# A change to a kernel

A Trainium2 kernel in Tile. Each change is traced through the code before it is run; then its result is given, and at the end why.

## The inputs

From the reference program:

~~~python
D_MODEL = 2048
BATCH = 1
SEQ = 512
DEPTH = 1
N_MIXERS = 3
PLE_DIM = 256
D_FF = 4 * D_MODEL
CHUNK = 64
EPS = 1e-6
GLA_HEADS = 4
GLA_DK = D_MODEL // 2 // GLA_HEADS
GLA_DV = D_MODEL // GLA_HEADS
GLA_GATE_RANK = 16
GLA_GATE_NORM = 16.0
HGRN_EXPAND = 128
HGRN_HEADS = D_MODEL // HGRN_EXPAND
HGRN_DK = HGRN_EXPAND
HGRN_DV = D_MODEL // HGRN_HEADS
SSM_EXPAND = 2
SSM_DINNER = SSM_EXPAND * D_MODEL
SSM_HEADDIM = 64
SSM_HEADS = SSM_DINNER // SSM_HEADDIM
SSM_GROUPS = 8
SSM_STATE = 128
SSM_CONV = 4
SSM_CONV_DIM = SSM_DINNER + 2 * SSM_GROUPS * SSM_STATE
N_GLA = len(range(0, DEPTH, N_MIXERS))
N_HGRN = len(range(1, DEPTH, N_MIXERS))
N_SSM = len(range(2, DEPTH, N_MIXERS))
kernel_name = 'hybrid_gla_hgrn2_mamba2_trunk'
~~~

The reference program's inputs, by name, type and shape:

~~~text
x: float32 [1, 512, 2048]
p: float32 [1, 1, 512, 256]
norm_mix: float32 [1, 2048]
norm_mlp: float32 [1, 2048]
norm_ple: float32 [1, 2048]
norm_final: float32 [2048]
w_up: float32 [1, 2048, 8192]
w_down: float32 [1, 8192, 2048]
w_ple_proj: float32 [1, 256, 2048]
w_ple_gate: float32 [1, 2048, 2048]
gla_w_in: float32 [1, 2048, 6160]
gla_w_gk2: float32 [1, 16, 1024]
gla_b_gk: float32 [1, 1024]
gla_gn: float32 [1, 512]
gla_w_out: float32 [1, 2048, 2048]
hgrn_lb_logits: float32 [1, 2048]
hgrn_w_in: float32 [0, 2048, 8192]
hgrn_gn: float32 [0, 128]
hgrn_w_out: float32 [0, 2048, 2048]
ssm_w_in: float32 [0, 2048, 10304]
ssm_conv_w: float32 [0, 4, 6144]
ssm_conv_b: float32 [0, 6144]
ssm_dt_bias: float32 [0, 64]
ssm_a_log: float32 [0, 64]
ssm_d: float32 [0, 64]
ssm_norm: float32 [0, 4096]
ssm_w_out: float32 [0, 4096, 2048]
~~~

## The kernel

This version passes the check below. Parts that the changes do not touch are left out, as marked.

~~~python
from contextlib import ExitStack
import numpy as np
import concourse.bass as bass
import concourse.tile as tile
from concourse import mybir
from concourse._compat import with_exitstack
F32 = mybir.dt.float32
F32R = mybir.dt.float32r
U8 = mybir.dt.uint8
I32 = mybir.dt.int32
AF = mybir.ActivationFunctionType
ALU = mybir.AluOpType
P = 128
T = 512
D = 2048
DFF = 8192
NK = D // P
NTT = T // P
H = 4
DK = 256
DV = 512
RANK = 16
PLE = 256
EPS = 1e-6
QUARTERS = (16, 4, 1)
REGIONS = ((0, 96), (96, 160), (160, 192))
NKP = NK // 2
HT = T // 2
NG = DFF // 256
SLICES = (4, 3, 3, 3, 3)
PLAIN = (0, 3, 7)
_INS = [
# ... lines 33 to 35 left out
def shape_constants():
# ... lines 37 to 47 left out
    masks.append(np.tile(np.eye(P, dtype=np.float32), (1, NTT)))
    return ident, restart, np.ascontiguousarray(np.concatenate(masks, axis=1))
@with_exitstack
def trunk_kernel(ctx, tc, a, out):
    nc = tc.nc
    const = ctx.enter_context(tc.tile_pool(name="const", bufs=1))
    wpool = ctx.enter_context(tc.tile_pool(name="wpool", bufs=1))
    spool = ctx.enter_context(tc.tile_pool(name="spool", bufs=34))
    small = ctx.enter_context(tc.tile_pool(name="small", bufs=8))
    scope = ExitStack()
    acon = scope.enter_context(tc.tile_pool(name="acon", bufs=1))
    apool = scope.enter_context(tc.tile_pool(name="apool", bufs=2))
    mm = ctx.enter_context(tc.tile_pool(name="mm", bufs=6, space=bass.MemoryType.PSUM))
    at = ctx.enter_context(tc.tile_pool(name="at", bufs=2, space=bass.MemoryType.PSUM))
    dram = ctx.enter_context(tc.tile_pool(name="dram", bufs=1, space=bass.MemoryType.DRAM))
    def slot(shape, name, dtype=F32):
        return spool.tile(shape, dtype, tag="s", name=name)
    def tiny(shape, name):
        return small.tile(shape, F32, tag="tiny", name=name)
    def bank(name):
        return mm.tile([P, 512], F32, tag="mm", name=name)
    def abank(name):
        return at.tile([P, 512], F32, tag="at", name=name)
    ident = const.tile([P, P], F32, name="ident")
    nc.sync.dma_start(ident, a["c_ident"])
    ones = const.tile([P, P], F32, name="ones")
    nc.vector.memset(ones, 1.0)
    VOFF = {}
    vcols = const.tile([P, 64], F32, name="vcols")
    off = 0
    for n in ("norm_mix", "norm_mlp", "norm_ple", "gla_b_gk", "gla_gn"):
        VOFF[n] = off
        off += a[n].shape[1] // P
    vrows = [const.tile([n, P], F32, name=f"vrows{b}") for b, n in enumerate((16, off - 16))]
    for n in VOFF:
        k = a[n].shape[1] // P
        eng, dst = (nc.scalar, vrows[0]) if n == "norm_mix" else (nc.gpsimd, vrows[1][VOFF[n] - 16:VOFF[n] - 16 + k, :])
        eng.dma_start(dst, a[n].rearrange("o (k p) -> (o k) p", p=P))
    def vec_columns(b):
        n, o = ((16, 0), (off - 16, 16))[b]
        ps = bank(f"ps_vec{b}")
        nc.tensor.transpose(out=ps[:, :n], in_=vrows[b], identity=ident[:n, :n])
        nc.vector.tensor_copy(vcols[:, o:o + n], ps[:, :n])
    def vec(n, k):
        return vcols[:, VOFF[n] + k:VOFF[n] + k + 1]
    restart = acon.tile([P, T], F32, name="restart")
    masks = acon.tile([P, 384 * len(QUARTERS) + T], U8, name="masks")
    att_diag = acon.tile([P, T], F32, name="att_diag")
    warm = bank("ps_warm")
    for _ in range(9):
        nc.tensor.matmul(warm[:, :P], lhsT=ones, rhs=ones, start=True, stop=True)
    xT_d = dram.tile([NK, P, T], F32, name="xT_d")
    gated_d = dram.tile([NK, P, T], F32, name="gated_d")
    h_d = dram.tile([NKP, P, 2, T], F32, name="h_d")
    z_d = dram.tile([NG, P, 2, T], F32, name="z_d")
    pp_d = dram.tile([NTT, P, D], F32, name="pp_d")
    wpool.tile([P, 2048], F32, tag="raw", name="raw_size", bufs=3)
    def wtile(shape, tag, name, dtype=F32):
        return wpool.tile(shape, dtype, tag=tag, name=name, bufs={"raw": 3, "whi": 4, "wlo": 4, "ld": 2}[tag])
    def load_w(src, shape, name):
        raw = wtile(shape, "raw", f"raw_{name}")
        nc.sync.dma_start(raw, src)
        hi = wtile(shape, "whi", f"whi_{name}", F32R)
        nc.scalar.copy(hi, raw)
        lo = wtile(shape, "wlo", f"wlo_{name}", F32R)
        nc.vector.tensor_tensor(out=lo, in0=raw, in1=hi.bitcast(F32), op=ALU.subtract)
        return hi, lo
    def w_rows(w, k0, nk, c0, nc_):
        return w[k0 * P:(k0 + nk) * P, c0:c0 + nc_].rearrange("(k p) c -> p k c", p=P)
    def mm3(ps, wa, wb, first, last):
        nc.tensor.matmul(ps, lhsT=wa[0], rhs=wb[0], start=first, stop=False)
        nc.tensor.matmul(ps, lhsT=wa[0], rhs=wb[1], start=False, stop=False)
        nc.tensor.matmul(ps, lhsT=wa[1], rhs=wb[0], start=False, stop=last)
    def hl(t):
        return t[:, 0, :], t[:, 1, :]
    def step(bg):
        if bg is not None:
            next(bg, None)
    def proj_a(w, k0, xs, c0, ncols, evac, bg=None, name="pa"):
        n = len(xs)
        for g in range(ncols // 256):
            pss = [bank(f"ps_{name}{g}_{i}") for i in range(2)]
            for k4 in range(n // 4):
                hi, lo = load_w(w_rows(w, k0 + 4 * k4, 4, c0 + 256 * g, 256), [P, 4, 256], f"{name}{g}_{k4}")
                for kk in range(4):
                    k = 4 * k4 + kk
                    for i in range(2):
                        s = slice(i * P, (i + 1) * P)
                        mm3(pss[i], (hi[:, kk, s], lo[:, kk, s]), hl(xs[k]), k == 0, k == n - 1)
                step(bg)
            for i in range(2):
                evac(2 * g + i, pss[i])
    def proj_b(w, xs, c0, evac, bg=None, name="pb"):
        n = len(xs)
        pss = [bank(f"ps_{name}_{t}") for t in range(NTT)]
# ... lines 143 to 153 left out
    def rstd_of(ssum, n, w, name):
        ms = tiny([P, w], f"ms_{name}")
        nc.vector.tensor_scalar(out=ms, in0=ssum, scalar1=1.0 / n, scalar2=EPS, op0=ALU.mult, op1=ALU.add)
        hb = small.tile([P, w], I32, tag="tiny", name=f"hb_{name}")
# ... lines 158 to 169 left out
    def token_sums(sq, name):
        ps = abank(f"ps_ts_{name}")
        for t in range(NTT):
            nc.tensor.matmul(ps[:, t:t + 1], lhsT=sq[:, t * P:(t + 1) * P], rhs=ones[:, :1], start=True, stop=True)
        return ps[:, :NTT]
    def bcast(r, dst, name):
        dg = slot([P, NTT, P], f"dg_{name}")
        nc.vector.tensor_tensor(
            out=dg, in0=ident.unsqueeze(1).broadcast_to([P, NTT, P]),
            in1=r.unsqueeze(2).broadcast_to([P, NTT, P]), op=ALU.mult)
        ps = abank(f"ps_bc_{name}")
        nc.tensor.matmul(ps, lhsT=ones, rhs=dg.rearrange("p a b -> p (a b)"), start=True, stop=True)
        nc.scalar.copy(dst, ps)
    x2 = a["x"].rearrange("o t d -> (o t) d")
    w_in = a["gla_w_in"].rearrange("o k c -> (o k) c")
    rb = const.tile([P, T], F32, name="rb")
    rtok = const.tile([P, NTT], F32, name="rtok")
    rinv = const.tile([P, NTT], F32, name="rinv")
    ssq = const.tile([P, 8, NTT], F32, name="ssq")
    X = [None] * NK
    def load(shape, name):
        return wtile(shape, "ld", name)
    xc = [None] * (NK // 2)
    def x_load(cc):
        xc[cc] = slot([P, NTT, 256], f"x_{cc}")
        nc.sync.dma_start(xc[cc], x2[:, cc * 256:(cc + 1) * 256].rearrange("(j p) c -> p j c", p=P))
    def x_tile(k):
        ps = abank(f"ps_xT{k}")
        for j in range(NTT):
            nc.tensor.transpose(
                out=ps[:, j * P:(j + 1) * P], in_=xc[k // 2][:, j, (k % 2) * P:(k % 2 + 1) * P], identity=ident)
        if k == 0:
            vec_columns(0)
        xt = slot([P, 2, T], f"X_{k}", F32R)
        nc.scalar.activation(out=xt[:, 0, :], in_=ps, func=AF.Copy, scale=vec("norm_mix", k))
        nc.vector.scalar_tensor_tensor(
            out=xt[:, 1, :], in0=ps, scalar=vec("norm_mix", k), in1=xt[:, 0, :].bitcast(F32),
            op0=ALU.mult, op1=ALU.subtract)
        X[k] = xt
        raw = slot([P, T], f"xr_{k}")
        nc.vector.tensor_copy(raw, ps)
        nc.gpsimd.dma_start(xT_d[k], raw)
    def x_squares(cc):
        junk = slot([P, NTT, 256], f"xsq_{cc}")
        for j in range(NTT):
            nc.scalar.activation(
                out=junk[:, j, :], in_=xc[cc][:, j, :], func=AF.Square, accum_out=ssq[:, cc, j:j + 1])
# ... lines 217 to 221 left out
    def evac_q(h):
        q[h] = slot([P, 2, T], f"q_{h}")
        def f(i, ps):
            nc.vector.scalar_tensor_tensor(
                out=q[h][:, i, :], in0=ps, scalar=DK ** -0.5, in1=rb, op0=ALU.mult, op1=ALU.mult)
        return f
    def evac_k(h):
        k_[h] = slot([P, 2, T], f"k_{h}")
        def f(i, ps):
            nc.vector.tensor_tensor(out=k_[h][:, i, :], in0=ps, in1=rb, op=ALU.mult)
        return f
    ps_lr = bank("ps_lr")
    pss = [bank(f"ps_qk0_{i}") for i in range(4)]
    wqk = [None] * (NK // 4)
    def qk_weights(k4):
        wqk[k4] = [
            load_w(w_rows(w_in, 4 * k4, 4, 1024 * b, 256), [P, 4, 256], f"qk0_{b}_{k4}") for b in range(2)]
    def low_rank(k):
        wt = ws[k // 8][:, k % 8, :]
        if k:
            nc.tensor.matmul(ps_lr[:96, :], lhsT=wt[:, :96], rhs=X[k][:, 1, :], start=False, stop=False)
        nc.tensor.matmul(ps_lr, lhsT=wt, rhs=X[k][:, 0, :], start=k == 0, stop=k == NK - 1)
        if not k:
            nc.tensor.matmul(ps_lr[:96, :], lhsT=wt[:, :96], rhs=X[k][:, 1, :], start=False, stop=False)
    x_load(0)
    x_tile(0)
    qk_weights(0)
    x_tile(1)
    x_load(1)
    x_squares(0)
    ready = 2
    for k in range(NK):
        if k % 4 == 1 and k < NK - 3:
            qk_weights(k // 4 + 1)
        for i in range(4):
            hi, lo = wqk[k // 4][i // 2]
            s = slice((i % 2) * P, (i % 2 + 1) * P)
            mm3(pss[i], (hi[:, k % 4, s], lo[:, k % 4, s]), hl(X[k]), k == 0, k == NK - 1)
        if k == 0:
            vec_columns(1)
            lr_raw = slot([P, NK, RANK], "lr_raw")
            nc.scalar.dma_start(lr_raw, w_in[:, 6144:6160].rearrange("(k p) c -> p k c", p=P))
            ws = []
            for b in range(2):
                t = slot([P, NK // 2, P], f"lr_w{b}", F32R)
                nc.vector.memset(t.bitcast(F32), 0.0)
                nc.vector.tensor_copy(t, t.bitcast(F32))
                src = lr_raw[:, b * 8:(b + 1) * 8, :]
                for o in (0, 32, 64):
                    nc.scalar.copy(t[:, :, o:o + RANK], src)
                nc.vector.tensor_tensor(out=t[:, :, 96:96 + RANK], in0=src, in1=t[:, :, 0:RANK].bitcast(F32), op=ALU.subtract)
                ws.append(t)
        if k > 1:
            low_rank(k - 2)
        for _ in range(2):
            if ready < NK:
                if ready % 2 == 0 and ready // 2 + 1 < NK // 2:
                    x_load(ready // 2 + 1)
                x_tile(ready)
                if ready % 2:
                    x_squares(ready // 2)
                ready += 1
        if k == 2:
            w2_raw = slot([P, 1024], "w2_raw")
            nc.gpsimd.memset(w2_raw, 0.0)
            for b in (0, 32, 64, 96):
                nc.gpsimd.dma_start(w2_raw[b:b + RANK, :], a["gla_w_gk2"].rearrange("o r c -> (o r) c"))
            W2 = slot([P, 1024], "W2", F32R)
            nc.scalar.copy(W2, w2_raw)
            nc.vector.tensor_tensor(out=W2[64:96, :], in0=w2_raw[64:96, :], in1=W2[64:96, :].bitcast(F32), op=ALU.subtract)
            nc.gpsimd.dma_start(restart, a["c_restart"])
            nc.gpsimd.memset(att_diag, 0.0)
            nm = a["c_masks"].shape[1]
            for o in range(0, nm, 1024):
                w = min(1024, nm - o)
                mf = slot([P, w], f"mask_f{o}")
                nc.gpsimd.dma_start(mf, a["c_masks"][:, o:o + w])
                nc.gpsimd.tensor_copy(masks[:, o:o + w], mf)
        if k == NK - 4:
            ssum = tiny([P, NTT], "ssum_x")
            nc.vector.tensor_reduce(out=ssum, in_=ssq.rearrange("p c j -> p j c"), axis=mybir.AxisListType.X, op=ALU.add)
            r = rstd_of(ssum, D, NTT, "x")
            nc.vector.tensor_copy(rtok, r)
# ... lines 305 to 312 left out
    L = slot([P, T], "L", F32R)
# ... lines 314 to 340 left out
    AH = [None] * 3
    def scores(h):
# ... lines 343 to 356 left out
        ps = abank(f"ps_l64_{h}")
# ... lines 358 to 362 left out
        def put64():
            nc.vector.tensor_copy(
                att_diag.rearrange("p (j t) -> p j t", t=P)[:64, :, 64:],
                ps[:64, :256].rearrange("p (j t) -> p j t", t=64))
        def make(n):
# ... lines 368 to 379 left out
            qt = apool.tile([P, 2, NTT, 192], F32, tag="qt", name=f"qt_{h}_{n}")
            def region(i):
                a, b = REGIONS[i]
                return qt.rearrange("p d j x -> p (d j) x")[:, :, a:b].rearrange(
                    "p g (b f t) -> p g b f t", f=3 - i, t=n)
            def later(x, i):
                return x.rearrange("p d (g b f t) -> p (d g) b f t", g=NTT, f=4, t=n)[:, :, :, i + 1:, :]
# ... lines 387 to 394 left out
        def use(n, kt, qt):
            pss = [abank(f"ps_l{n}_{h}_{b}") for b in range(2)]
            for j in range(NTT):
                for d in range(2):
                    nc.tensor.matmul(
                        pss[j // 2][:, (j % 2) * 192:(j % 2 + 1) * 192], lhsT=kt[:, d, j * P:(j + 1) * P],
                        rhs=qt[:, d, j, :], start=d == 0, stop=d == 1)
            return pss
        def put(n, pss):
            m0 = 384 * QUARTERS.index(n)
            for b in range(2):
                for i, (x, y) in enumerate(REGIONS):
                    def cut(t):
                        return t.rearrange("p (g x) -> p g x", g=2)[:, :, x:y].rearrange(
                            "p g (b f t) -> p g b f t", f=3 - i, t=n)
                    nc.vector.copy_predicated(
                        out=att_diag[:, b * 256:(b + 1) * 256].rearrange(
                            "p (g b f t) -> p g b f t", g=2, f=4, t=n)[:, :, :, i + 1:, :],
                        mask=cut(masks[:, m0:m0 + 384]), data=cut(pss[b][:, :384]))
# ... lines 414 to 446 left out
        def off(dst, sj, t0, nt):
            for d in range(2):
                nc.tensor.matmul(
                    dst, lhsT=ek[:, d, sj * P:(sj + 1) * P], rhs=eq[:, d, t0 * P:(t0 + nt) * P],
                    start=d == 0, stop=d == 1)
# ... lines 452 to 473 left out
    G = [None] * H
    def evac_v(h):
        v[h] = [None] * NTT
        def f(t, ps):
            r = rtok[:, t:t + 1]
            if t == NTT - 1:
                vt = slot([P, DV], f"v_{h}_{t}")
                nc.scalar.activation(out=vt, in_=ps, func=AF.Copy, scale=r)
            else:
                vt = slot([P, 2, DV], f"v_{h}_{t}", F32R)
                nc.scalar.activation(out=vt[:, 0, :], in_=ps, func=AF.Copy, scale=r)
                nc.vector.scalar_tensor_tensor(
                    out=vt[:, 1, :], in0=ps, scalar=r, in1=vt[:, 0, :].bitcast(F32), op0=ALU.mult, op1=ALU.subtract)
            v[h][t] = vt
# ... lines 488 to 490 left out
        def f(i, ps):
            g = G[h][i // 2]
            nc.vector.tensor_tensor(out=g[:, i % 2, :], in0=ps, in1=rb, op=ALU.mult)
            if i % 2:
                sg = slot([P, 2, T], f"sg_{h}_{i // 2}")
                nc.scalar.activation(out=sg, in_=g, func=AF.Sigmoid)
                for b in range(2):
                    nc.vector.scalar_tensor_tensor(
                        out=g[:, b, :], in0=sg[:, b, :], scalar=vec("gla_gn", i - 1 + b), in1=g[:, b, :],
                        op0=ALU.mult, op1=ALU.mult)
        return f
    GH = [None] * NK
    def load_gated(i):
        raw = slot([P, T], f"gr_{i}")
        nc.gpsimd.dma_start(raw, gated_d[i])
        split_gated(i, raw)
    def split_gated(i, src):
        t = slot([P, 2, T], f"GH_{i}", F32R)
        nc.scalar.copy(t[:, 0, :], src)
        nc.vector.tensor_tensor(out=t[:, 1, :], in0=src, in1=t[:, 0, :].bitcast(F32), op=ALU.subtract)
        GH[i] = t
# ... lines 512 to 541 left out
    def chain(*gens):
        for g in gens:
            if g is not None:
                yield from g
    def drain(g):
        for _ in g:
            pass
    for h in range(H):
        if h:
# ... lines 551 to 554 left out
            bg = scores(h)
        else:
            bg = chain(decay(h), scores(h))
        proj_b(w_in, X, 2048 + 512 * h, evac_v(h), bg, f"v{h}")
# ... lines 559 to 561 left out
    for i in range(12):
        load_gated(i)
        step(bg)
    drain(bg)
    scope.close()
    mpool = ctx.enter_context(tc.tile_pool(name="mpool", bufs=1))
    def spare_tile(shape, name):
        return mpool.tile(shape, F32, tag="d", name=name)
    def temp(name):
        return spare_tile([P, T], name)
    def wide(name):
        return mpool.tile([P, 8, HT], F32, tag="w", name=name)
    acc2 = mpool.tile([P, T], F32, tag="acc2", name="acc2")
    def add_squares(src, name, first):
        if first:
            nc.scalar.activation(out=acc2, in_=src, func=AF.Square)
        else:
            sq = temp(f"sq_{name}")
            nc.scalar.activation(out=sq, in_=src, func=AF.Square)
            nc.vector.tensor_tensor(out=acc2, in0=acc2, in1=sq, op=ALU.add)
    S3, S1, R2, R4, A11, A12, A22 = range(7)
    spare = {}
    def operand_slots(kp, name):
        sums_ = [slot([P, 4, HT], f"{name}S{p}_{kp}", F32R) for p in range(2)]
        if kp % 2 == 0:
            b_ = [slot([P, 4, HT], f"{name}A{p}_{kp}", F32R) for p in range(2)]
            spare[name] = b_
            runs = [[(0, 3, b_[p][:, 0:3, :])] for p in range(2)]
        else:
            e = slot([P, 4, HT], f"{name}A_{kp}", F32R)
            b_ = spare[name]
            runs = [[(0, 2, e[:, 2 * p:2 * p + 2, :]), (2, 1, b_[p][:, 3:4, :])] for p in range(2)]
# ... lines 594 to 598 left out
    def operands(kp, u, d, name):
        sums_, runs, ops = operand_slots(kp, name)
        ub = u.rearrange("p k (h t) -> p (k h) t", h=2)
        nc.vector.tensor_tensor(out=d[:, 0:2, :], in0=ub[:, 0:2, :], in1=ub[:, 1:4:2, :], op=ALU.subtract)
        nc.vector.tensor_tensor(out=d[:, 2, :], in0=ub[:, 0, :], in1=d[:, 1, :], op=ALU.subtract)
        nc.vector.tensor_tensor(out=d[:, 3, :], in0=ub[:, 2, :], in1=d[:, 2, :], op=ALU.subtract)
        nc.scalar.copy(sums_[0], d)
        nc.vector.tensor_tensor(out=sums_[1], in0=d, in1=sums_[0].bitcast(F32), op=ALU.subtract)
        for (o, n, hi), (_, _, lo) in zip(*runs):
            for first, m, blk in ((0, 1, 0), (1, 1, 2), (2, 1, 3)) if n < 3 else ((0, 1, 0), (1, 2, 2)):
                if not o <= first < o + n:
                    continue
                src = ub[:, blk:blk + m, :]
                f = first - o
                nc.scalar.copy(hi[:, f:f + m, :], src)
                nc.vector.tensor_tensor(
                    out=lo[:, f:f + m, :], in0=src, in1=hi[:, f:f + m, :].bitcast(F32), op=ALU.subtract)
        return ops
    late = {}
    XOPS = [None] * NKP
    def evac_out(i, ps):
        kp = i // 2
        if i % 2 == 0:
            late["x"] = load([P, 2, T], f"xres_{kp}")
            nc.gpsimd.dma_start(late["x"], xT_d[i:i + 2].rearrange("k p t -> p k t"))
            if kp == 5:
                late["s"] = wtile([P, 2, 2, T], "raw", "u_late")
            if kp in (5, 6):
                late["u"] = late["s"][:, kp - 5, :, :]
            else:
                late["w"] = wide(f"u_{kp}")
                late["u"] = late["w"][:, 0:4, :].rearrange("p (a h) t -> p a (h t)", a=2)
            late[kp] = late["u"]
        h = late["x"][:, i % 2, :]
        nc.vector.tensor_tensor(out=h, in0=ps, in1=h, op=ALU.add)
        nc.vector.scalar_tensor_tensor(
            out=late["u"][:, i % 2, :], in0=h, scalar=vec("norm_mlp", i), in1=rb, op0=ALU.mult, op1=ALU.mult)
        add_squares(h, f"mlp_{i}", i == 0)
        if i % 2:
            nc.gpsimd.dma_start(h_d[kp], late["x"])
            if kp < 5:
                XOPS[kp] = operands(kp, late["u"], late["w"][:, 4:8, :], "X")
    w_out = a["gla_w_out"].rearrange("o k c -> (o k) c")
    proj_a(w_out, 0, GH, 0, D, evac_out, None, "wo")
    for kp in (5, 6, 7):
        XOPS[kp] = operands(kp, late[kp], late["w"][:, 4:8, :], "X")
    f2 = mpool.tile([P, T], F32, tag="f2", name="f2")
    g2 = mpool.tile([P, T], F32, tag="g2", name="g2")
    def rest_of_scale():
        ssum = token_sums(acc2, "mlp")
        ms = tiny([P, NTT], "ms2")
        nc.vector.tensor_scalar(out=ms, in0=ssum, scalar1=1.0 / D, scalar2=EPS, op0=ALU.mult, op1=ALU.add)
        r = rstd_of(ssum, D, NTT, "mlp")
        f = tiny([P, NTT], "f")
        nc.vector.tensor_tensor(out=f, in0=r, in1=rinv, op=ALU.mult)
        ft = tiny([P, NTT], "ft")
        nc.vector.tensor_tensor(out=ft, in0=f, in1=f, op=ALU.mult)
        bcast(ft, f2, "f2")
        gi_ = tiny([P, NTT], "gi")
        nc.vector.tensor_tensor(out=gi_, in0=ms, in1=r, op=ALU.mult)
        nc.vector.tensor_tensor(out=gi_, in0=gi_, in1=rtok, op=ALU.mult)
        gt = tiny([P, NTT], "gt")
        nc.vector.tensor_tensor(out=gt, in0=gi_, in1=gi_, op=ALU.mult)
        bcast(gt, g2, "g2")
    w_up = a["w_up"].rearrange("o k c -> (o k) c")
    w_dn = a["w_down"].rearrange("o k c -> (o k) c")
    B11, T1, T3, B22, B21, T2, T4 = range(1, 8)
    PRODUCTS = ((A11, B11), (R2, T2), (S3, T3), (S1, T1), (A12, B21), (R4, B22), (A22, T4))
    BANK = ((0, 0), (0, 1), (1, 0), (1, 1), (2, 0), (2, 1), (3, 0))
    def group_banks(g, name):
        out_ = []
        for b in range(4):
            pool, tag = (at, "at") if g % 2 and b > 1 else (mm, "mm")
            out_.append(pool.tile([P, 2, HT], F32, tag=tag, name=f"ps_{name}_{b}"))
        return out_
    def chunk_sums(w, k4, g, name):
        raw = wtile([P, 2, 8, P], "raw", f"raw_{name}")
        rows = raw.rearrange("p q (k b n) c -> p (q k) b (n c)", k=2, b=2)
        nc.sync.dma_start(rows[:, :, 0, :], w_rows(w, 4 * k4, 4, 256 * g, 256))
        tc.keep_in_program_order(nc.vector.tensor_tensor(
            out=raw[:, :, 2:4, :], in0=raw[:, :, 1:5:3, :], in1=raw[:, :, 0:1, :].broadcast_to([P, 2, 2, P]),
            op=ALU.add))
        nc.vector.tensor_tensor(out=raw[:, :, 6, :], in0=raw[:, :, 2, :], in1=raw[:, :, 4, :], op=ALU.add)
        nc.vector.tensor_tensor(out=raw[:, :, 7, :], in0=raw[:, :, 6, :], in1=raw[:, :, 5, :], op=ALU.add)
        return raw
    def chunk(ps, raw, k4, xops, first, last, name):
        for q_ in range(2):
            hi = wtile([P, 8, P], "whi", f"whi_{name}_{q_}", F32R)
            nc.scalar.copy(hi[:, 1:8, :], raw[:, q_, 1:8, :])
            lo = wtile([P, 8, P], "wlo", f"wlo_{name}_{q_}", F32R)
            nc.vector.tensor_tensor(
                out=lo[:, 1:8, :], in0=raw[:, q_, 1:8, :], in1=hi[:, 1:8, :].bitcast(F32), op=ALU.subtract)
            for n, (xa, wb) in enumerate(PRODUCTS):
                b, half = BANK[n]
                xh, xl = xops[2 * k4 + q_][xa]
                dst = ps[b][:, half, :]
                nc.tensor.matmul(
                    dst, lhsT=hi[:, wb, :], rhs=xh, start=first and q_ == 0 and half == 0, stop=False)
                nc.tensor.matmul(dst, lhsT=hi[:, wb, :], rhs=xl, start=False, stop=False)
                nc.tensor.matmul(
                    dst, lhsT=lo[:, wb, :], rhs=xh, start=False, stop=last and q_ == 1 and (b == 3 or half == 1))
    def combine(ps, name):
        e = wide(f"e_{name}")
        nc.scalar.copy(e[:, 4, :], ps[0][:, 0, :])
        nc.vector.tensor_tensor(out=e[:, 7, :], in0=ps[0][:, 1, :], in1=e[:, 4, :], op=ALU.subtract)
        nc.vector.tensor_tensor(out=e[:, 6, :], in0=e[:, 7, :], in1=ps[1][:, 0, :], op=ALU.subtract)
        nc.vector.tensor_tensor(
            out=e[:, 3:6:2, :], in0=ps[1][:, 1:2, :].broadcast_to([P, 2, HT]), in1=e[:, 6:8, :], op=ALU.add)
        nc.vector.tensor_tensor(out=e[:, 0:3:2, :], in0=ps[2], in1=e[:, 4:6, :], op=ALU.add)
        nc.vector.tensor_tensor(out=e[:, 1, :], in0=ps[3][:, 0, :], in1=e[:, 6, :], op=ALU.subtract)
        return e[:, 0:4, :].rearrange("p (f h) t -> p f (h t)", f=2)
    def hidden(g, ps):
        z = combine(ps, f"up{g}")
        nc.scalar.activation(out=z, in_=z, func=AF.Relu)
        nc.scalar.activation(out=z, in_=z, func=AF.Square)
        for f in range(2):
            nc.gpsimd.dma_start(z_d[g, :, f, :], z[:, 1 - f, :])
    def residual_in(s_, g):
        hs = load([P, 2, T], f"h_{s_}_{g}")
        nc.gpsimd.dma_start(hs, h_d[g])
        if s_ == 0:
            nc.vector.tensor_tensor(out=hs, in0=hs, in1=g2.unsqueeze(1).broadcast_to([P, 2, T]), op=ALU.mult)
        return hs
    def residual_out(s_, g, hs):
        if s_ == len(SLICES) - 1:
            nc.vector.tensor_tensor(out=hs, in0=hs, in1=f2.unsqueeze(1).broadcast_to([P, 2, T]), op=ALU.mult)
        nc.gpsimd.dma_start(h_d[g], hs)
    def add_slice(s_, g, ps):
        z = combine(ps, f"dn{s_}_{g}")
        hs = residual_in(s_, g)
        for f in range(2):
            nc.vector.tensor_tensor(out=hs[:, f, :], in0=hs[:, f, :], in1=z[:, 1 - f, :], op=ALU.add)
        residual_out(s_, g, hs)
    ZOPS = [None] * NG
    ZH = [None] * (2 * NG)
    def hidden_operands(kp, u, d):
        ub = u.rearrange("p k (h t) -> p (k h) t", h=2)
        uh, ul, dh, dl = (slot([P, 4, HT], f"Z{n}_{kp}", F32R) for n in ("h", "l", "dh", "dl"))
        nc.scalar.copy(uh, ub)
        nc.vector.tensor_tensor(out=d[:, 0:2, :], in0=ub[:, 0:2, :], in1=ub[:, 1:4:2, :], op=ALU.subtract)
        nc.vector.tensor_tensor(out=d[:, 2, :], in0=ub[:, 0, :], in1=d[:, 1, :], op=ALU.subtract)
        nc.vector.tensor_tensor(out=d[:, 3, :], in0=ub[:, 2, :], in1=d[:, 2, :], op=ALU.subtract)
        nc.scalar.copy(dh, d)
        nc.vector.tensor_tensor(out=ul, in0=ub, in1=uh.bitcast(F32), op=ALU.subtract)
        nc.vector.tensor_tensor(out=dl, in0=d, in1=dh.bitcast(F32), op=ALU.subtract)
        ZOPS[kp] = [(dh[:, o, :], dl[:, o, :]) for o in range(4)] + [(uh[:, o, :], ul[:, o, :]) for o in (0, 2, 3)]
        for k in range(2):
            ZH[2 * kp + k] = [t[:, 2 * k:2 * k + 2, :].rearrange("p h t -> p (h t)") for t in (uh, ul)]
    def plain_chunk(ps, k4, g, first, last, name):
        hi, lo = load_w(w_rows(w_dn, 4 * k4, 4, 256 * g, 256), [P, 4, 256], name)
        for kk in range(4):
            for i in range(2):
                s = slice(i * P, (i + 1) * P)
                mm3(ps[i], (hi[:, kk, s], lo[:, kk, s]), ZH[4 * k4 + kk], first and kk == 0, last and kk == 3)
    def add_plain(s_, g, ps):
        hs = residual_in(s_, g)
        for i in range(2):
            nc.vector.tensor_tensor(out=hs[:, i, :], in0=hs[:, i, :], in1=ps[i], op=ALU.add)
        residual_out(s_, g, hs)
    built = [0]
    def build(kc):
        for kp in (2 * kc, 2 * kc + 1):
            u = load([P, 2, T], f"z_{kp}")
            nc.gpsimd.dma_start(u, z_d[kp])
            d = spare_tile([P, 4, HT], f"zd_{kp}")
            hidden_operands(kp, u, d)
    def build_to(n):
        while built[0] < min(n, NG // 2):
            build(built[0])
            built[0] += 1
    todo = []
    def flush():
        while todo:
            todo.pop(0)()
    w_pp = a["w_ple_proj"].rearrange("o k c -> (o k) c")
    PT = []
    def embedding():
        p_raw = slot([P, NTT, PLE], "p_raw")
        nc.gpsimd.dma_start(p_raw, a["p"].rearrange("l o (j p) c -> p (l o j) c", p=P))
        for k in range(PLE // P):
            ps = bank(f"ps_pT{k}")
            for j in range(NTT):
                nc.tensor.transpose(
                    out=ps[:, j * P:(j + 1) * P], in_=p_raw[:, j, k * P:(k + 1) * P], identity=ident)
            t = slot([P, 2, T], f"PT_{k}", F32R)
            nc.scalar.copy(t[:, 0, :], ps)
            nc.vector.tensor_tensor(out=t[:, 1, :], in0=ps, in1=t[:, 0, :].bitcast(F32), op=ALU.subtract)
            PT.append(t)
    def project_embedding(gi):
        hi, lo = load_w(w_rows(w_pp, 0, 2, 512 * gi, 512), [P, 2, 512], f"wp{gi}")
        for t2 in range(NTT // 2):
            o = load([P, 2, 512], f"pp_{gi}_{t2}")
            for t in range(2):
                ts_ = slice((2 * t2 + t) * P, (2 * t2 + t + 1) * P)
                ps = bank(f"ps_ple{gi}_{t2}_{t}")
                for k in range(2):
                    mm3(ps, (PT[k][:, 0, ts_], PT[k][:, 1, ts_]), (hi[:, k, :], lo[:, k, :]), k == 0, k == 1)
                nc.scalar.copy(o[:, t, :], ps)
            nc.gpsimd.dma_start(
                pp_d[2 * t2:2 * t2 + 2, :, 512 * gi:512 * gi + 512].rearrange("t p c -> p t c"), o)
    work = []
    for g in range(NG):
        for k4 in range(NK // 4):
            work.append((0, g, k4, k4 == 0, k4 == NK // 4 - 1))
    c0 = 0
    for s_, nc_ in enumerate(SLICES):
        for g in range(NKP):
            for j in range(nc_):
                work.append((1 + s_, g, c0 + j, j == 0, j == nc_ - 1))
        c0 += nc_
    def raw_of(n):
        if n >= len(work):
            return None
        stage, g, k4, _, _ = work[n]
        if stage == 0:
            return chunk_sums(w_up, k4, g, f"up{g}_{k4}")
        if g not in PLAIN:
            return chunk_sums(w_dn, k4, g, f"dn{g}_{k4}")
    raw_next = raw_of(0)
    ps = None
    for n, (stage, g, k4, first, last) in enumerate(work):
        raw, raw_next = raw_next, raw_of(n + 1)
        s_ = stage - 1
        if stage == 0:
            name = f"up{g}"
            if first:
                ps = group_banks(g, name)
            chunk(ps, raw, k4, XOPS, first, last, f"{name}_{k4}")
            if g == 0 and k4 == 2:
                rest_of_scale()
            if g == NG - 1 and k4 == 0:
                embedding()
        else:
            end = sum(SLICES[:stage])
            if s_ == 0 and g == 0 and first:
                for i in range(4):
                    build_to(i // 2 + 1)
                    project_embedding(i)
            if g == 0:
                build_to(k4 + 1)
            name = f"d{s_}_{g}"
            if g in PLAIN:
                if first:
                    ps = [bank(f"ps_{name}_{i}") for i in range(2)]
                plain_chunk(ps, k4, g, first, last, f"{name}_{k4}")
            else:
                if first:
                    ps = group_banks(g not in (1, 5), name)
                chunk(ps, raw, k4, ZOPS, first, last, f"{name}_{k4}")
            if g == 2 and last and 8 * (SLICES[s_] + 1) <= 34:
                build_to(end + 1)
        if todo and not first:
            flush()
        if last:
            if stage == 0:
                todo.append(lambda g=g, ps=ps: hidden(g, ps))
            else:
                todo.append(lambda s_=s_, g=g, ps=ps: (add_plain if g in PLAIN else add_slice)(s_, g, ps))
    flush()
    turn = [0]
    def temp(name):
        turn[0] += 1
        return spare_tile([P, T], name) if turn[0] % 2 else mpool.tile([P, T], F32, tag="w", name=name)
    U = [None] * NK
    h1 = [None] * NKP
    r3 = const.tile([P, NTT], F32, name="r3")
    acc2 = mpool.tile([P, T], F32, tag="acc2", name="acc3")
    def h_of(i):
        return h1[i // 2][:, i % 2, :]
    def residual(kp):
        h1[kp] = slot([P, 2, T], f"hf_{kp}")
        nc.gpsimd.dma_start(h1[kp], h_d[kp])
        for i in (2 * kp, 2 * kp + 1):
            t = slot([P, 2, T], f"U_{i}", F32R)
            nc.scalar.activation(out=t[:, 0, :], in_=h_of(i), func=AF.Copy, scale=vec("norm_ple", i))
            nc.vector.scalar_tensor_tensor(
                out=t[:, 1, :], in0=h_of(i), scalar=vec("norm_ple", i), in1=t[:, 0, :].bitcast(F32),
                op0=ALU.mult, op1=ALU.subtract)
            U[i] = t
            if i == 0:
                nc.scalar.activation(out=acc2, in_=h_of(i), func=AF.Square)
            else:
                sq = temp(f"sq_ple_{i}")
                nc.scalar.activation(out=sq, in_=h_of(i), func=AF.Square)
                nc.vector.tensor_tensor(out=acc2, in0=acc2, in1=sq, op=ALU.add)
    nf = [slot([P, 1024], f"nf_{b}") for b in range(2)]
    for b in range(2):
# ... lines 886 to 889 left out
    ssf = const.tile([P, NTT, 5], F32, name="ssf")
    GROUPS = ((0, 512), (512, 512), (1024, 512), (1536, 256), (1792, 256))
    def embed(t, gi):
        c0, w = GROUPS[gi]
        ts_ = slice(t * P, (t + 1) * P)
        pp = load([P, w], f"ppr{t}_{gi}")
        tc.keep_in_program_order(nc.gpsimd.dma_start(pp, pp_d[t, :, c0:c0 + w]))
        ph = abank(f"ps_h{t}_{gi}")
        for j in range(w // P):
            nc.tensor.transpose(out=ph[:, j * P:(j + 1) * P], in_=h_of(c0 // P + j)[:, ts_], identity=ident)
        return pp, ph[:, :w]
    def finish(t, gi, psg, pp, ph):
        c0, w = GROUPS[gi]
        sg = temp(f"gate{t}_{gi}")
        nc.scalar.activation(out=sg[:, :w], in_=psg[:, :w], func=AF.Sigmoid, scale=r3[:, t:t + 1])
        nc.vector.tensor_tensor(out=sg[:, :w], in0=sg[:, :w], in1=pp, op=ALU.mult)
        d = hn[t][c0 // 1024][:, c0 % 1024:c0 % 1024 + w]
        nc.vector.tensor_tensor(out=d, in0=sg[:, :w], in1=ph, op=ALU.add)
        nc.scalar.activation(out=sg[:, :w], in_=d, func=AF.Square, accum_out=ssf[:, t, gi:gi + 1])
        nc.vector.tensor_tensor(out=d, in0=d, in1=nf[c0 // 1024][:, c0 % 1024:c0 % 1024 + w], op=ALU.mult)
    for gi, (c0, w) in enumerate(GROUPS):
# ... lines 911 to 948 left out
def kernel(**inputs):
# ... lines 950 to 954 left out
    def give(name, arr):
        arr = np.ascontiguousarray(arr)
        arrays[f"in_{name}"] = arr
        aps[name] = nc.dram_tensor(
            f"in_{name}", arr.shape, mybir.dt.from_np(arr.dtype), kind="ExternalInput").ap()
# ... lines 960 to 963 left out
    out = nc.dram_tensor("out_0", (T, D), F32, kind="ExternalOutput").ap()
# ... lines 965 to 969 left out
~~~

## The check

Each version is built for the chip and then run in the instruction-level simulator with its race detector on. The run must end, and the outputs must be finite and agree with the reference within bounds. A version can fail by a data race, a semaphore race, a deadlock, NaN or inf, wrong values, a read of memory that it has not written, or a refusal by the build. The simulator fills memory that was never written with NaN and refuses most reads of bytes that still belong to an earlier tile. Tile gives a tile its slot at its first write; tiles of one tag take their slots in the order in which the code first writes them, while other ready work may be reordered; a deadlock over slots is found when the kernel is built.

## Change 1, to the kernel above

~~~diff
--- before.py
+++ after.py
@@ -100,6 +100,7 @@
     gated_d = dram.tile([NK, P, T], F32, name="gated_d")
     h_d = dram.tile([NKP, P, 2, T], F32, name="h_d")
     z_d = dram.tile([NG, P, 2, T], F32, name="z_d")
+    zd_d = dram.tile([NG, P, 4, HT], F32, name="zd_d")
     pp_d = dram.tile([NTT, P, D], F32, name="pp_d")
     wpool.tile([P, 2048], F32, tag="raw", name="raw_size", bufs=3)
     def wtile(shape, tag, name, dtype=F32):
@@ -248,6 +249,7 @@
     qk_weights(0)
     x_tile(1)
     x_load(1)
+    x_load(2)
     x_squares(0)
     ready = 2
     for k in range(NK):
@@ -275,8 +277,8 @@
             low_rank(k - 2)
         for _ in range(2):
             if ready < NK:
-                if ready % 2 == 0 and ready // 2 + 1 < NK // 2:
-                    x_load(ready // 2 + 1)
+                if ready % 2 == 0 and ready // 2 + 2 < NK // 2:
+                    x_load(ready // 2 + 2)
                 x_tile(ready)
                 if ready % 2:
                     x_squares(ready // 2)
@@ -565,13 +567,13 @@
     drain(bg)
     scope.close()
     mpool = ctx.enter_context(tc.tile_pool(name="mpool", bufs=1))
-    def spare_tile(shape, name):
-        return mpool.tile(shape, F32, tag="d", name=name)
     def temp(name):
-        return spare_tile([P, T], name)
+        return mpool.tile([P, T], F32, tag="d", name=name)
     def wide(name):
         return mpool.tile([P, 8, HT], F32, tag="w", name=name)
     acc2 = mpool.tile([P, T], F32, tag="acc2", name="acc2")
+    def load2(shape, name):
+        return mpool.tile(shape, F32, tag="ld2", name=name)
     def add_squares(src, name, first):
         if first:
             nc.scalar.activation(out=acc2, in_=src, func=AF.Square)
@@ -614,35 +616,75 @@
                 nc.vector.tensor_tensor(
                     out=lo[:, f:f + m, :], in0=src, in1=hi[:, f:f + m, :].bitcast(F32), op=ALU.subtract)
         return ops
+    w_up = a["w_up"].rearrange("o k c -> (o k) c")
+    w_dn = a["w_down"].rearrange("o k c -> (o k) c")
+    B11, T1, T3, B22, B21, T2, T4 = range(1, 8)
+    PRODUCTS = ((A11, B11), (R2, T2), (S3, T3), (S1, T1), (A12, B21), (R4, B22), (A22, T4))
+    BANK = ((0, 0), (0, 1), (1, 0), (1, 1), (2, 0), (2, 1), (3, 0))
+    def chunk_sums(w, k4, g, name):
+        raw = wtile([P, 2, 8, P], "raw", f"raw_{name}")
+        rows = raw.rearrange("p q (k b n) c -> p (q k) b (n c)", k=2, b=2)
+        nc.sync.dma_start(rows[:, :, 0, :], w_rows(w, 4 * k4, 4, 256 * g, 256))
+        tc.keep_in_program_order(nc.vector.tensor_tensor(
+            out=raw[:, :, 2:4, :], in0=raw[:, :, 1:5:3, :], in1=raw[:, :, 0:1, :].broadcast_to([P, 2, 2, P]),
+            op=ALU.add))
+        nc.vector.tensor_tensor(out=raw[:, :, 6, :], in0=raw[:, :, 2, :], in1=raw[:, :, 4, :], op=ALU.add)
+        nc.vector.tensor_tensor(out=raw[:, :, 7, :], in0=raw[:, :, 6, :], in1=raw[:, :, 5, :], op=ALU.add)
+        return raw
+    work = []
+    for g in range(NG):
+        for k4 in range(NK // 4):
+            work.append((0, g, k4, k4 == 0, k4 == NK // 4 - 1))
+    c0 = 0
+    for s_, nc_ in enumerate(SLICES):
+        for g in range(NKP):
+            for j in range(nc_):
+                work.append((1 + s_, g, c0 + j, j == 0, j == nc_ - 1))
+        c0 += nc_
+    def raw_of(n):
+        if n >= len(work):
+            return None
+        stage, g, k4, _, _ = work[n]
+        if stage == 0:
+            return chunk_sums(w_up, k4, g, f"up{g}_{k4}")
+        if g not in PLAIN:
+            return chunk_sums(w_dn, k4, g, f"dn{g}_{k4}")
     late = {}
     XOPS = [None] * NKP
+    first_raw = []
+    def scale_out(i, h):
+        nc.vector.scalar_tensor_tensor(
+            out=late["u"][:, i % 2, :], in0=h, scalar=vec("norm_mlp", i), in1=rb, op0=ALU.mult, op1=ALU.mult)
     def evac_out(i, ps):
         kp = i // 2
         if i % 2 == 0:
-            late["x"] = load([P, 2, T], f"xres_{kp}")
+            late["x"] = (load2 if kp == 5 else load)([P, 2, T], f"xres_{kp}")
             nc.gpsimd.dma_start(late["x"], xT_d[i:i + 2].rearrange("k p t -> p k t"))
-            if kp == 5:
-                late["s"] = wtile([P, 2, 2, T], "raw", "u_late")
             if kp in (5, 6):
-                late["u"] = late["s"][:, kp - 5, :, :]
+                late["u"] = late["x"]
             else:
                 late["w"] = wide(f"u_{kp}")
                 late["u"] = late["w"][:, 0:4, :].rearrange("p (a h) t -> p a (h t)", a=2)
             late[kp] = late["u"]
         h = late["x"][:, i % 2, :]
         nc.vector.tensor_tensor(out=h, in0=ps, in1=h, op=ALU.add)
-        nc.vector.scalar_tensor_tensor(
-            out=late["u"][:, i % 2, :], in0=h, scalar=vec("norm_mlp", i), in1=rb, op0=ALU.mult, op1=ALU.mult)
         add_squares(h, f"mlp_{i}", i == 0)
+        if kp not in (5, 6):
+            scale_out(i, h)
         if i % 2:
             nc.gpsimd.dma_start(h_d[kp], late["x"])
+            if kp in (5, 6):
+                for j in range(2):
+                    scale_out(i - 1 + j, late["x"][:, j, :])
+            if i == 13:
+                first_raw.append(raw_of(0))
             if kp < 5:
                 XOPS[kp] = operands(kp, late["u"], late["w"][:, 4:8, :], "X")
     w_out = a["gla_w_out"].rearrange("o k c -> (o k) c")
     proj_a(w_out, 0, GH, 0, D, evac_out, None, "wo")
     for kp in (5, 6, 7):
         XOPS[kp] = operands(kp, late[kp], late["w"][:, 4:8, :], "X")
-    f2 = mpool.tile([P, T], F32, tag="f2", name="f2")
+    F2 = []
     g2 = mpool.tile([P, T], F32, tag="g2", name="g2")
     def rest_of_scale():
         ssum = token_sums(acc2, "mlp")
@@ -653,34 +695,20 @@
         nc.vector.tensor_tensor(out=f, in0=r, in1=rinv, op=ALU.mult)
         ft = tiny([P, NTT], "ft")
         nc.vector.tensor_tensor(out=ft, in0=f, in1=f, op=ALU.mult)
-        bcast(ft, f2, "f2")
+        F2.append(mpool.tile([P, T], F32, tag="acc2", name="f2"))
+        bcast(ft, F2[0], "f2")
         gi_ = tiny([P, NTT], "gi")
         nc.vector.tensor_tensor(out=gi_, in0=ms, in1=r, op=ALU.mult)
         nc.vector.tensor_tensor(out=gi_, in0=gi_, in1=rtok, op=ALU.mult)
         gt = tiny([P, NTT], "gt")
         nc.vector.tensor_tensor(out=gt, in0=gi_, in1=gi_, op=ALU.mult)
         bcast(gt, g2, "g2")
-    w_up = a["w_up"].rearrange("o k c -> (o k) c")
-    w_dn = a["w_down"].rearrange("o k c -> (o k) c")
-    B11, T1, T3, B22, B21, T2, T4 = range(1, 8)
-    PRODUCTS = ((A11, B11), (R2, T2), (S3, T3), (S1, T1), (A12, B21), (R4, B22), (A22, T4))
-    BANK = ((0, 0), (0, 1), (1, 0), (1, 1), (2, 0), (2, 1), (3, 0))
     def group_banks(g, name):
         out_ = []
         for b in range(4):
             pool, tag = (at, "at") if g % 2 and b > 1 else (mm, "mm")
             out_.append(pool.tile([P, 2, HT], F32, tag=tag, name=f"ps_{name}_{b}"))
         return out_
-    def chunk_sums(w, k4, g, name):
-        raw = wtile([P, 2, 8, P], "raw", f"raw_{name}")
-        rows = raw.rearrange("p q (k b n) c -> p (q k) b (n c)", k=2, b=2)
-        nc.sync.dma_start(rows[:, :, 0, :], w_rows(w, 4 * k4, 4, 256 * g, 256))
-        tc.keep_in_program_order(nc.vector.tensor_tensor(
-            out=raw[:, :, 2:4, :], in0=raw[:, :, 1:5:3, :], in1=raw[:, :, 0:1, :].broadcast_to([P, 2, 2, P]),
-            op=ALU.add))
-        nc.vector.tensor_tensor(out=raw[:, :, 6, :], in0=raw[:, :, 2, :], in1=raw[:, :, 4, :], op=ALU.add)
-        nc.vector.tensor_tensor(out=raw[:, :, 7, :], in0=raw[:, :, 6, :], in1=raw[:, :, 5, :], op=ALU.add)
-        return raw
     def chunk(ps, raw, k4, xops, first, last, name):
         for q_ in range(2):
             hi = wtile([P, 8, P], "whi", f"whi_{name}_{q_}", F32R)
@@ -706,13 +734,16 @@
             out=e[:, 3:6:2, :], in0=ps[1][:, 1:2, :].broadcast_to([P, 2, HT]), in1=e[:, 6:8, :], op=ALU.add)
         nc.vector.tensor_tensor(out=e[:, 0:3:2, :], in0=ps[2], in1=e[:, 4:6, :], op=ALU.add)
         nc.vector.tensor_tensor(out=e[:, 1, :], in0=ps[3][:, 0, :], in1=e[:, 6, :], op=ALU.subtract)
-        return e[:, 0:4, :].rearrange("p (f h) t -> p f (h t)", f=2)
+        return e, e[:, 0:4, :].rearrange("p (f h) t -> p f (h t)", f=2)
     def hidden(g, ps):
-        z = combine(ps, f"up{g}")
+        e, z = combine(ps, f"up{g}")
         nc.scalar.activation(out=z, in_=z, func=AF.Relu)
         nc.scalar.activation(out=z, in_=z, func=AF.Square)
         for f in range(2):
             nc.gpsimd.dma_start(z_d[g, :, f, :], z[:, 1 - f, :])
+        for o, x, y in ((4, 2, 3), (5, 3, 1), (6, 2, 5), (7, 0, 6)):
+            nc.vector.tensor_tensor(out=e[:, o, :], in0=e[:, x, :], in1=e[:, y, :], op=ALU.subtract)
+        nc.gpsimd.dma_start(zd_d[g], e[:, 4:8, :])
     def residual_in(s_, g):
         hs = load([P, 2, T], f"h_{s_}_{g}")
         nc.gpsimd.dma_start(hs, h_d[g])
@@ -721,29 +752,23 @@
         return hs
     def residual_out(s_, g, hs):
         if s_ == len(SLICES) - 1:
-            nc.vector.tensor_tensor(out=hs, in0=hs, in1=f2.unsqueeze(1).broadcast_to([P, 2, T]), op=ALU.mult)
+            nc.vector.tensor_tensor(out=hs, in0=hs, in1=F2[0].unsqueeze(1).broadcast_to([P, 2, T]), op=ALU.mult)
         nc.gpsimd.dma_start(h_d[g], hs)
     def add_slice(s_, g, ps):
-        z = combine(ps, f"dn{s_}_{g}")
+        _, z = combine(ps, f"dn{s_}_{g}")
         hs = residual_in(s_, g)
         for f in range(2):
             nc.vector.tensor_tensor(out=hs[:, f, :], in0=hs[:, f, :], in1=z[:, 1 - f, :], op=ALU.add)
         residual_out(s_, g, hs)
     ZOPS = [None] * NG
     ZH = [None] * (2 * NG)
-    def hidden_operands(kp, u, d):
-        ub = u.rearrange("p k (h t) -> p (k h) t", h=2)
-        uh, ul, dh, dl = (slot([P, 4, HT], f"Z{n}_{kp}", F32R) for n in ("h", "l", "dh", "dl"))
-        nc.scalar.copy(uh, ub)
-        nc.vector.tensor_tensor(out=d[:, 0:2, :], in0=ub[:, 0:2, :], in1=ub[:, 1:4:2, :], op=ALU.subtract)
-        nc.vector.tensor_tensor(out=d[:, 2, :], in0=ub[:, 0, :], in1=d[:, 1, :], op=ALU.subtract)
-        nc.vector.tensor_tensor(out=d[:, 3, :], in0=ub[:, 2, :], in1=d[:, 2, :], op=ALU.subtract)
-        nc.scalar.copy(dh, d)
-        nc.vector.tensor_tensor(out=ul, in0=ub, in1=uh.bitcast(F32), op=ALU.subtract)
-        nc.vector.tensor_tensor(out=dl, in0=d, in1=dh.bitcast(F32), op=ALU.subtract)
-        ZOPS[kp] = [(dh[:, o, :], dl[:, o, :]) for o in range(4)] + [(uh[:, o, :], ul[:, o, :]) for o in (0, 2, 3)]
-        for k in range(2):
-            ZH[2 * kp + k] = [t[:, 2 * k:2 * k + 2, :].rearrange("p h t -> p (h t)") for t in (uh, ul)]
+    def split(src, kp, name):
+        x = (load if (kp % 2) ^ (name == "u") else load2)([P, 4, HT], f"z{name}_{kp}")
+        nc.gpsimd.dma_start(x, src)
+        h, l = (slot([P, 4, HT], f"Z{name}{n}_{kp}", F32R) for n in ("h", "l"))
+        nc.scalar.copy(h, x)
+        nc.vector.tensor_tensor(out=l, in0=x, in1=h.bitcast(F32), op=ALU.subtract)
+        return h, l
     def plain_chunk(ps, k4, g, first, last, name):
         hi, lo = load_w(w_rows(w_dn, 4 * k4, 4, 256 * g, 256), [P, 4, 256], name)
         for kk in range(4):
@@ -755,17 +780,21 @@
         for i in range(2):
             nc.vector.tensor_tensor(out=hs[:, i, :], in0=hs[:, i, :], in1=ps[i], op=ALU.add)
         residual_out(s_, g, hs)
-    built = [0]
-    def build(kc):
-        for kp in (2 * kc, 2 * kc + 1):
-            u = load([P, 2, T], f"z_{kp}")
-            nc.gpsimd.dma_start(u, z_d[kp])
-            d = spare_tile([P, 4, HT], f"zd_{kp}")
-            hidden_operands(kp, u, d)
+    built = [0, 0]
     def build_to(n):
         while built[0] < min(n, NG // 2):
-            build(built[0])
+            for kp in (2 * built[0], 2 * built[0] + 1):
+                u = split(z_d[kp].rearrange("p k (h t) -> p (k h) t", h=2), kp, "u")
+                ZOPS[kp] = [None] * 4 + [(u[0][:, o, :], u[1][:, o, :]) for o in (0, 2, 3)]
+                for k in range(2):
+                    ZH[2 * kp + k] = [t[:, 2 * k:2 * k + 2, :].rearrange("p h t -> p (h t)") for t in u]
             built[0] += 1
+    def build_sums_to(n):
+        while built[1] < min(n, NG // 2):
+            for kp in (2 * built[1], 2 * built[1] + 1):
+                d = split(zd_d[kp], kp, "d")
+                ZOPS[kp][:4] = [(d[0][:, o, :], d[1][:, o, :]) for o in range(4)]
+            built[1] += 1
     todo = []
     def flush():
         while todo:
@@ -786,35 +815,15 @@
             PT.append(t)
     def project_embedding(gi):
         hi, lo = load_w(w_rows(w_pp, 0, 2, 512 * gi, 512), [P, 2, 512], f"wp{gi}")
-        for t2 in range(NTT // 2):
-            o = load([P, 2, 512], f"pp_{gi}_{t2}")
-            for t in range(2):
-                ts_ = slice((2 * t2 + t) * P, (2 * t2 + t + 1) * P)
-                ps = bank(f"ps_ple{gi}_{t2}_{t}")
-                for k in range(2):
-                    mm3(ps, (PT[k][:, 0, ts_], PT[k][:, 1, ts_]), (hi[:, k, :], lo[:, k, :]), k == 0, k == 1)
-                nc.scalar.copy(o[:, t, :], ps)
-            nc.gpsimd.dma_start(
-                pp_d[2 * t2:2 * t2 + 2, :, 512 * gi:512 * gi + 512].rearrange("t p c -> p t c"), o)
-    work = []
-    for g in range(NG):
-        for k4 in range(NK // 4):
-            work.append((0, g, k4, k4 == 0, k4 == NK // 4 - 1))
-    c0 = 0
-    for s_, nc_ in enumerate(SLICES):
-        for g in range(NKP):
-            for j in range(nc_):
-                work.append((1 + s_, g, c0 + j, j == 0, j == nc_ - 1))
-        c0 += nc_
-    def raw_of(n):
-        if n >= len(work):
-            return None
-        stage, g, k4, _, _ = work[n]
-        if stage == 0:
-            return chunk_sums(w_up, k4, g, f"up{g}_{k4}")
-        if g not in PLAIN:
-            return chunk_sums(w_dn, k4, g, f"dn{g}_{k4}")
-    raw_next = raw_of(0)
+        o = wide(f"pp_{gi}").rearrange("p (a b) t -> p a (b t)", b=2)
+        for t in range(NTT):
+            ts_ = slice(t * P, (t + 1) * P)
+            ps = bank(f"ps_ple{gi}_{t}")
+            for k in range(2):
+                mm3(ps, (PT[k][:, 0, ts_], PT[k][:, 1, ts_]), (hi[:, k, :], lo[:, k, :]), k == 0, k == 1)
+            nc.scalar.copy(o[:, t, :], ps)
+        nc.scalar.dma_start(pp_d[:, :, 512 * gi:512 * gi + 512].rearrange("t p c -> p t c"), o)
+    raw_next = first_raw[0]
     ps = None
     for n, (stage, g, k4, first, last) in enumerate(work):
         raw, raw_next = raw_next, raw_of(n + 1)
@@ -830,23 +839,26 @@
                 embedding()
         else:
             end = sum(SLICES[:stage])
-            if s_ == 0 and g == 0 and first:
-                for i in range(4):
-                    build_to(i // 2 + 1)
-                    project_embedding(i)
             if g == 0:
                 build_to(k4 + 1)
+            if g == 1:
+                build_sums_to(k4 + 1)
             name = f"d{s_}_{g}"
             if g in PLAIN:
                 if first:
                     ps = [bank(f"ps_{name}_{i}") for i in range(2)]
                 plain_chunk(ps, k4, g, first, last, f"{name}_{k4}")
+                if s_ == 0 and g == 0:
+                    build_to(k4 + 2)
+                    project_embedding(k4)
+                    build_sums_to(k4 + 1)
             else:
                 if first:
                     ps = group_banks(g not in (1, 5), name)
                 chunk(ps, raw, k4, ZOPS, first, last, f"{name}_{k4}")
             if g == 2 and last and 8 * (SLICES[s_] + 1) <= 34:
                 build_to(end + 1)
+                build_sums_to(end + 1)
         if todo and not first:
             flush()
         if last:
@@ -858,7 +870,7 @@
     turn = [0]
     def temp(name):
         turn[0] += 1
-        return spare_tile([P, T], name) if turn[0] % 2 else mpool.tile([P, T], F32, tag="w", name=name)
+        return mpool.tile([P, T], F32, tag="d", name=name) if turn[0] % 2 else mpool.tile([P, T], F32, tag="w", name=name)
     U = [None] * NK
     h1 = [None] * NKP
     r3 = const.tile([P, NTT], F32, name="r3")
~~~

### Trace

1. The diff, in order.
   - New DRAM tile `zd_d`.
   - `x_load` runs one tile further ahead (tag "s").
   - `spare_tile` goes, so tag "d" now holds only `[P, T]`; new `load2` has tag "ld2", one buffer.
   - `chunk_sums`, `work` and `raw_of` move up.
   - `evac_out` keeps u of kp 5 and 6 inside `late["x"]`, and calls `raw_of(0)` at i == 13.
   - `f2` becomes `F2[0]` under tag "acc2".
   - `combine` also returns `e`; `hidden` computes the differences and stores them in `zd_d`.
   - `hidden_operands` becomes `split`, called by `build_to` and `build_sums_to` (tag "s").
   - `project_embedding` writes through `wide` and a scalar-queue DMA.
   - The stage-1 loop calls these builders at new places.

2. Space in `mpool`, per partition. Before: "d" 4 KiB (`[P, 4, HT]`), "w" 8, "acc2" 2, "f2" 2, "g2" 2, in all 18 KiB. After: "d" 2, "w" 8, "acc2" 2, "ld2" 4, "g2" 2, in all 18 KiB. The total does not move.

3. Does `F2` on tag "acc2" overwrite the sum of squares? `token_sums(acc2, "mlp")` reads it first; `bcast(ft, F2[0], "f2")` writes later, from a value that depends on that read. `acc3` follows the last `residual_out`. One buffer passes along three tiles in sequence, so this closes.

4. In-place u for kp 5 and 6. For odd i the lines run `add_squares(h, ...)`, `nc.gpsimd.dma_start(h_d[kp], late["x"])`, then two `scale_out` calls over j = 0, 1. Does the scaling overtake the DMA's read? Both touch the same tile, and Tile tracks that write after read with a semaphore. Indices: i = 11 gives vec columns 10 and 11 into halves 0 and 1. xres_5 sits in "ld2", xres_6 and xres_7 in the two "ld" buffers, so all three can be live until the operands of 5, 6 and 7. Nothing is lost here.

5. `raw_of(0)` at i == 13 (g = 6 of `proj_a`) takes one of three "raw" buffers until the first `chunk`. Group 7 then loads four raws through the other two, each released once hi and lo are made. The earlier `u_late` held a raw buffer over even more loads, and slots come from a free pool. `w_up` and `work` are defined above the call, and `raw_next = first_raw[0]` matches work item 0.

6. Differences in `hidden`. `z_d[g, :, f, :]` takes `z[:, 1 - f, :]`, so ub0, ub1, ub2, ub3 are e2, e3, e0, e1. The old d0 = ub0−ub1 = e2−e3; d1 = ub1−ub3 = e3−e1; d2 = ub0−d1 = e2−e5; d3 = ub2−d2 = e0−e6. The tuples `(4, 2, 3), (5, 3, 1), (6, 2, 5), (7, 0, 6)` say exactly that, and blocks 4 to 7 are no longer needed by `combine`. Values agree. All operands are SBUF fp32 on VectorE.

7. `split`: shape `[P, 4, HT]` is 4 KiB, fitting "ld" and "ld2". u of even kp goes to "ld2" and odd to "ld"; d the other way round. Each is released after the copy and the subtraction. `ZOPS[kp][:4]` is filled after `build_to` made the list, since every `build_sums_to` follows a `build_to` of at least the same count. In s_ = 0, g = 0 only `ZH` is read, so missing sums do no harm there.

8. `project_embedding`: `o` is `[P, 4, 512]` in the 8 KiB "w" buffer; four banks are copied in, then one DMA stores all four t. "w" is also used by `combine`, in turn. The flush of hidden(31) runs only after the first chunk of group 0 and after the k4 = 0 additions. Does `build_to(1)` then read `z_d[0]`, `z_d[1]` only? Yes; those were stored long before. kc 15 is read in the last slices.

9. Slots of tag "s" in stage 1, where `bufs=34`. One `split` takes two slots (h, l). A kc has two kp, so u of a kc takes 4 and d of a kc takes 4. The four kc of slice 0 need 32. What does g = 0 add? By trips:
   - k4 = 0: `build_to(1)` 4; `build_to(2)` 8; `build_sums_to(1)` brings 12. With two `PT` tiles, 14.
   - k4 = 1: `build_to(3)` u 12; `build_sums_to(2)` d 8; total 20, with PT 22.
   - k4 = 2: `build_to(4)` u 16; `build_sums_to(3)` d 12; total 28, with PT 30.
   - k4 = 3: `build_to(k4 + 2)` is `build_to(5)`. Is it capped at the slice's end? The loop is `while built[0] < min(n, NG // 2)`, and NG // 2 is 16, so kc 4 is built: u 20, d 12, total 32, with PT 34. `project_embedding(3)` is the last reader of PT, freeing 2. Then `build_sums_to(4)` needs four slots: kp 6 takes the two left (34), and kp 7 finds none.

10. Can anything be freed before kp 7's d tiles? u of kc 0 to 3 is read through `ZH` at g = 0, 3 and 7 and through `ZOPS` at the other g, so it lives until g = 7 of slice 0. d of kc 0 to 2 lives until g = 6. u of kc 4 is first read in slice 1. The XOPS tiles ended with stage 0 and are already counted as free. Thus 20 + 16 = 36 tiles must be live together in 34 slots.

11. Could reordering help? Tiles of one tag are first written in code order, so u of kp 8 and 9 comes ahead of d of kp 6 and 7. The first write of `Zdl`/`Zdh` for kp 7 waits for a release; the earliest release needs the g = 6 chunks, which follow g = 1, k4 = 3, whose matmuls read d of kp 7. That is a cycle. The guard `8 * (SLICES[s_] + 1) <= 34` at g == 2 (40 for slice 0) shows the same limit, and the new call bypasses it.

12. Early phase: the extra `x_load(2)` adds one slot ahead of time; the lines around k = 15 are partly left out, so its peak is not formed here.

13. Weighing: numbers and in-place orders hold. The one fault is the slot demand of 36 against 34 at s_ = 0, g = 0, k4 = 3, certain on every schedule. The forecast is a slot deadlock found when the kernel is built.

Verdict before the run: it deadlocks (chance of passing: 4 in 100).

### Result

The version deadlocked.

~~~text
DeadlockException: Deadlock detected!
Tile raw_dn2_0_14120 (needed by I-14121, InstDMACopy from kernel.py::627) is waiting for a slot of tag 'raw' of pool 'wpool' (bufs=3); all of that tag's slots are held by raw_dn1_1_13945, raw_dn1_2_14004, raw_dn1_3_14065.
Tile h_0_2_14476 (needed by I-14477, InstDMACopy from kernel.py::749) is waiting for a slot of tag 'ld' of pool 'wpool' (bufs=2); all of that tag's slots are held by h_0_1_14296, zd_7_13939.
Tile Zdh_7_13941 (needed by I-13943, InstTensorCopy from kernel.py::769) is waiting for a slot of tag 's' of pool 'spool' (bufs=34); all of that tag's slots are held by Zdh_0_13632, Zdh_1_13638, Zdh_2_13726, Zdh_3_13732, Zdh_4_13836, Zdh_5_13842, Zdh_6_13935, Zdl_0_13633, Zdl_1_13639, Zdl_2_13727, Zdl_3_13733, Zdl_4_13837, Zdl_5_13843, Zdl_6_13936, Zuh_0_13536, Zuh_1_13542, Zuh_2_13580, Zuh_3_13586, Zuh_4_13674, Zuh_5_13680, Zuh_6_13784, Zuh_7_13790, Zuh_8_13883, Zuh_9_13889, Zul_0_13537, Zul_1_13543, Zul_2_13581, Zul_3_13587, Zul_4_13675, Zul_5_13681, Zul_6_13785, Zul_7_13791, Zul_8_13884, Zu [cut]
Tile zu_13_15472 (needed by I-15473, InstDMACopy from kernel.py::767) is waiting for a slot of tag 'ld2' of pool 'mpool' (bufs=1); all of that tag's slots are held by zu_11_15419.
If the tiles on a line above must be live at the same time, raise bufs= for their tag or give some of them another tag.
  line 977, in kernel: with _tile.TileContext(nc) as tc:
~~~

## Trying a fix

Steps 9 to 11 found this: the cut "s" line shows `Zdh_7_13941` waiting for one of 34 slots while `Zuh_8_13883` and `Zuh_9_13889` hold some. `build_to(k4 + 2)` must stop at the slice's end, so that kc 4 waits for slots released by slice 0.

~~~diff
--- before.py
+++ after.py
@@ -850,5 +850,5 @@
                 plain_chunk(ps, k4, g, first, last, f"{name}_{k4}")
                 if s_ == 0 and g == 0:
-                    build_to(k4 + 2)
+                    build_to(min(k4 + 2, end))
                     project_embedding(k4)
                     build_sums_to(k4 + 1)
~~~

With `end` 4, slice 0 keeps 16 u and 16 d tiles, and 34 with the two `PT` tiles, which just fits. Later slices hold 24, and 32 once the guarded look-ahead at g == 2 runs. The waits on "raw", "ld" and "ld2" should go, since they follow from the stalled "s" tile. The remaining risk is a hidden wait around the shared "w" buffer or in the left-out tail, but the orders traced through those tags close, so a pass is likely. Chance of passing: 87 in 100.

The patched version passed the check.

The run confirms that capping the look-ahead ends the deadlock and that no second fault was hidden; the patched version was not run on a chip. The patch cures the fault and gives up the early build of kc 4's u tiles. The forecast's "32 once the guarded look-ahead" does not hold for the last slice: there `NG // 2` stops both builders, and 24 remain. Raising `bufs` would need two more slots.

## Why change 1 failed

The deciding rule is that the tiles of a tag which must be live together may not outnumber its slots; it comes from the code's `bufs=34` and from the message. Before the change, slice 0 at `g == 0` asked for at most `build_to(2)` around the embedding and `build_to(k4 + 1)` in the loop. With k4 at most 3, neither reached past kc 3, so only the guarded call at g == 2 looked beyond a slice.

On a chip. The build stops while the instructions are being ordered, so no program exists and nothing reaches a chip.

The trace in hindsight. Steps 9 to 11 decided it. Step 7 is false in "u of even kp goes to "ld2" and odd to "ld"; d the other way round": `(kp % 2) ^ (name == "u")` is true for u of even kp, so that goes to `load` ("ld") and u of odd kp to `load2` ("ld2"), while d of even kp goes to "ld2" and of odd kp to "ld". The message agrees: `zd_7` holds a slot of "ld" and `zu_11` the one of "ld2". The slip does not touch the count of tag "s". Step 12 rested on left-out lines; the patched version keeps the extra `x_load(2)`, so its pass settles that doubt for the check, along with the in-place u and the differences of step 6.

To carry over. When a prefetch call is moved into a loop, take its last trip and see whether its count goes past the current slice; then add up all tiles of the tag that must be live together at that point against `bufs`. A look-ahead past the slice is sound where that sum fits, as with the guarded call at g == 2.
